# A change to a kernel

A Trainium2 kernel in raw Bass. Each change is traced through the code before it is run; then its result is given, and at the end why.

## The inputs

From the reference program:

~~~python
D_MODEL = 1024
BATCH = 1
SEQ = 256
DEPTH = 2
D_FF = 2816
EPS = 1e-6
FOURIER_GROUPS = 8
FOURIER_GROUP_DIM = 128
FOURIER_WIDTH = FOURIER_GROUPS * FOURIER_GROUP_DIM
DIL_PAIRS = ((128, 1), (512, 4), (2048, 16))
DIL_HEADS_PER_GROUP = 2
DIL_HEAD_DIM = 64
DIL_HEADS = DIL_HEADS_PER_GROUP * len(DIL_PAIRS)
DIL_WIDTH = DIL_HEADS * DIL_HEAD_DIM
DIL_OUT_WIDTH = DIL_HEADS_PER_GROUP * DIL_HEAD_DIM
DIFF_HEADS = 4
DIFF_HEAD_DIM = 64
DIFF_QK_WIDTH = DIFF_HEADS * 2 * DIFF_HEAD_DIM
DIFF_V_DIM = 2 * DIFF_HEAD_DIM
DIFF_V_WIDTH = DIFF_HEADS * DIFF_V_DIM
SUBLN_EPS = 1e-5
Q_BLOCK = 128
IN_WIDTH = FOURIER_WIDTH + 3 * DIL_WIDTH + 2 * DIFF_QK_WIDTH + DIFF_V_WIDTH
N_BRANCHES = 3
NUM_BUCKETS = 32
MAX_DISTANCE = 1024
N_BIAS_HEADS = DIL_HEADS + DIFF_HEADS
NEG_INF = -1e30
DEPTH_2 = 1
MOBA_HEADS = 8
MOBA_HEAD_DIM = 128
MOBA_WIDTH = MOBA_HEADS * MOBA_HEAD_DIM
MOBA_BLOCK = 256
MOBA_TOPK = 3
MOBA_QCHUNK = 32
ROPE_DIM = MOBA_HEAD_DIM // 4
ROPE_THETA = 500000.0
def setup_inputs(seed=0):
    out = dict(first_inputs(seed))
    for name, value in second_inputs(seed + 1).items():
        if name != "x":
            out[name + "_2"] = value
    return out
def setup_inputs(seed=0):
    import zlib
    import numpy as np
    out = dict(_drawn_inputs(seed))
    spreads = {}
    factors = {}
    for name, (base, spread) in spreads.items():
        noise = np.random.default_rng([zlib.crc32(name.encode()), seed]).standard_normal(out[name].shape)
        drawn = base * np.exp(spread * noise) if base else spread * noise
        out[name] = jnp.asarray(drawn.astype(out[name].dtype))
    for name, factor in factors.items():
        out[name] = (out[name] * factor).astype(out[name].dtype)
    return out
~~~

## The kernel

This version passes the check below. Parts that the changes do not touch are left out, as marked.

~~~python
import math
from contextlib import ExitStack
import concourse.bass as bass
from concourse import mybir
import numpy as np
F32 = mybir.dt.float32
U32 = mybir.dt.uint32
I32 = mybir.dt.int32
F32R = mybir.dt.float32r
ALU = mybir.AluOpType
ACT = mybir.ActivationFunctionType
AX = mybir.AxisListType
P = 128
TOK = 256
TT = TOK // P
D = 1024
DC = D // P
# ... lines 18 to 28 left out
DIL_GROUPS, DIL_SLOTS, DH = 3, 2, 64
DIFF_HEADS = 4
BIAS_HEADS = DIL_GROUPS * DIL_SLOTS + DIFF_HEADS
BUCKETS, MAX_DISTANCE = 32, 1024
QK_CHUNKS = 2 * DIL_GROUPS + 2 * DIFF_HEADS
# ... lines 34 to 45 stand in the diff
RANK = 16
ROT = 32
# ... lines 48 to 58 left out
PAIRS = DC // 2
CAP = 64
# ... lines 61 to 63 left out
FFN1, QK0, V10, V20, G0, OUT0, FFN2 = 0, 66, 80, 88, 96, 133, 141
# ... lines 65 to 80 left out
K_ID, K_ONES, K_EPS, KONST = 0, 128, 384, 392
# ... lines 82 to 91 left out
AT_BIAS, AT_RING, AT_UNITS, AT_HS, AT_REST = 4384, 9504, 21792, 29984, 34080
SBUF_BASE, SBUF_FLOATS = 16512, 53208
def build(nc, stream, experts, x_in, konst_in, ada_in, c_in, layer_in, lam_in, cols_in, relb_in, onehot_in, konst1_in,
          konst2_in, norm_in, bias_rows, out):
    with ExitStack() as ctx:
        def sb(name, at, shape, dt=F32):
# ... lines 98 to 101 left out
        def sem(name):
            return ctx.enter_context(nc.semaphore(name))
# ... lines 104 to 119 left out
        hs = sb("hs", AT_HS, [P, DC, 2, TOK], F32R)
# ... lines 121 to 136 left out
        qk = rest("qk", 4096, QK_CHUNKS, TOK)
        vc = rest("vc", 7680, TT, 512)
        vb = rest("vb", 8704, TT, 384)
        a_tok = rest("a_tok", 9472, TT, D)
        S = [rest(f"S{i}", 11520 + 768 * i, 768) for i in range(3)] + [rest("S3", 0, 768)]
        C_MAX, C_SUM, C_REC = (8, 10, 28, 18), (12, 14, 30, 20), (24, 26, 59, 22)
        PT = [rest("PT0", 13824, 768), rest("PT1", 14592, 768), rest("PT2", 1536, 768)]
        oc = rest("oc", 15360, DIFF_HEADS, TOK)
        ocs = rest("ocs", 16384, DIFF_HEADS, 2, TOK, dt=F32R)
        obs = rest("obs", 1024, 2, TOK, dt=F32R)
# ... lines 147 to 228 left out
        rtok = small[:, 16:18]
        osum = small[:, 48:56]
        ps = ctx.enter_context(nc.psum_tensor("ps", [P, 8, 512], F32))
        ident = konst[:, K_ID:K_ID + P]
# ... lines 233 to 240 left out
        before = konst2[:, K2_BEFORE:K2_BEFORE + P]
# ... lines 242 to 252 left out
        def level_banks(v):
            return 0 if v == RAW_LEVEL + 1 else 4 if v == len(LEVELS) else 2 * ((v + 1) % 2)
# ... lines 255 to 261 stand in the diff
        BIAS_BANKS = (5, 3, 4, 7)
        LAST_BANKS = ((6, 7), (2, 5))
# ... lines 264 to 281 left out
        rtok_ready, rtok_taken = sem("rtok_ready"), sem("rtok_taken")
        qk_ready = sem("qk_ready")
        qk_taken, gates_scaled = sem("qk_taken"), sem("gates_scaled")
        gate_ready, gate_moved, up_ready, up_moved = sem("gate_ready"), sem("gate_moved"), sem("up_ready"), sem("up_moved")
# ... lines 286 to 292 stand in the diff
        ob_ready, ob_hi, ob_taken = sem("ob_ready"), sem("ob_hi"), sem("ob_taken")
        oc_ready, oc_taken = sem("oc_ready"), sem("oc_taken")
# ... lines 295 to 497 left out
        def _(a):
            def round_unit(l, k, g=0):
                t, pos = place_of(l, k)
                if pos == 0:
                    a.wait_ge(tile_landed[t % RING], landed_count(t, g))
                behind = 3 if l < LAYERS and FFN2 <= k < FFN2 + 3 else 4
                a.wait_ge(unit_started, l * LU + g * 12 + (k + 6 - behind))
                nc.scalar.activation(u_hi[buffer_of(l, k)][:, :], raw_unit(l, k), ACT.Copy).then_inc(unit_hi, 1)
# ... lines 506 to 522 left out
            def root(q, eps, bank=SSUM):
                a.wait_ge(ssum_ready, q + 1)
                nc.scalar.activation(std[:, 0:TOK], ps[:, bank, 0:TOK], ACT.Sqrt, bias=eps_col[eps],
                                     scale=1.0 / D).then_inc(std_ready, 1)
# ... lines 527 to 590 left out
            def first_unit(k):
                if k > 0:
                    a.wait_ge(tile_landed[0], 16)
                nc.scalar.activation(u_hi[k][:, :], ring[:, 0, k * UNIT:(k + 1) * UNIT], ACT.Copy).then_inc(unit_hi, 1)
            def take_vec(g):
                a.wait_ge(vec_ready, g + 1)
                nc.scalar.activation(vecs[0:BIAS_HEADS, g, :], ps[0:BIAS_HEADS, VEC_BANKS[g], :], ACT.Copy).then_inc(vec_taken, 1)
# ... lines 598 to 607 left out
            for l in range(LAYERS):
                ffn(l, 0)
                round_x(l * 3 + 1, LP_MIX)
                def take_proj(r):
# ... lines 612 to 620 stand in the diff
                        n = 512 - half * P
                        nc.scalar.activation(a_tok[:, t, P + half * 512:P + half * 512 + n], ps[:, SECOND_VALUES[2 * half + t], 0:n],
                                             ACT.Copy, scale=f).then_inc(proj_taken, 1)
                round_unit(l, QK0 + 2)
                for r in range(QK_CHUNKS):
                    round_unit(l, QK0 + r + 3)
                    if r == 1:
                        root(l * 3 + 1, EPS1, FSUM)
                def exps(u):
                    a.wait_ge(max_ready, l * UNITS + u + 1)
                    cm, cs, su = C_MAX[u % 4], C_SUM[u % 4], S[u % 4]
                    if u < DIL_UNITS:
                        nc.scalar.activation(su[:, :], su[:, :], ACT.Exp, bias=small[:, cm:cm + 1], accum_out=small[:, cs:cs + 1]).then_inc(exp_ready, 1)
                    else:
                        for m in range(2):
                            half = su[:, m * TOK:(m + 1) * TOK]
                            e = nc.scalar.activation(half, half, ACT.Exp, bias=small[:, cm + m:cm + m + 1], accum_out=small[:, cs + m:cs + m + 1])
# ... lines 638 to 646 stand in the diff
                        a.wait_ge(lamdot_ready, l + 1)
                        nc.scalar.activation(small[:, 2:4], small[:, 0:2], ACT.Exp).then_inc(lamexp_ready, 1)
                    if c == 2:
                        exps(0)
                    if c == 3:
                        exps(1)
                    if c == 5:
# ... lines 654 to 681 stand in the diff
                    nc.scalar.activation(fsin[:, j % 2, :, 0:P - 1], pq[:, :, COSINES:TOK], ACT.Copy).then_inc(sines_taken, 1)
                def round_four(j):
                    a.wait_ge(four_made, l * (FOURIER_GROUPS // 2) + j + 1)
                    nc.scalar.activation(fours[:, 2 * j:2 * j + 2, 0, :], fraw[:, j % 2, :, :], ACT.Copy).then_inc(four_hi, 1)
                for g in range(FOURIER_GROUPS):
                    a.wait_ge(dft1_ready, l * FOURIER_GROUPS + g + 1)
                    nc.scalar.activation(dft1[:, g % 2, :], ps[:, 4 + g % 2, 0:TOK], ACT.Copy).then_inc(dft1_taken, 1)
                    if g == 0:
                        take_proj(PROJ - 1)
                    if g == 2:
                        a.wait_ge(ossum_ready, l + 1)
                        nc.scalar.activation(osum, osum, ACT.Sqrt, bias=eps_col[SUBLN_EPS], scale=1.0 / P).then_inc(ostd_ready, 1)
# ... lines 694 to 701 left out
                nc.scalar.activation(ocs[:, :, 0, :], ps[:, 0:2, :].rearrange("p a (b c) -> p (a b) c", c=TOK), ACT.Copy, scale=small[:, 6:7]).then_inc(oc_hi, 1)
                def round_merged(m):
                    a.wait_ge(merged_made, l * DC + m + 1)
                    nc.scalar.activation(ms[:, m, 0, :], mraw[:, m % 2, :], ACT.Copy).then_inc(merged_hi, 1)
# ... lines 706 to 762 left out
            def soft_half(i):
                part = gtmp[:, i * 512:(i + 1) * 512]
# ... lines 765 to 767 left out
                nc.scalar.activation(part, part, ACT.Exp, scale=-1.0).then_inc(sp_ready, 1)
            def exps2(u):
                a.wait_ge(max_ready, U0 + u + 1)
                for m, (lo, hi) in enumerate(((0, 128), (128, 384))):
                    cm, cs, part = C_MAX[u % 3] + m, C_SUM[u % 3] + m, mS[u % 3][:, lo:hi]
                    e = nc.scalar.activation(part, part, ACT.Exp, bias=small[:, cm:cm + 1], accum_out=small[:, cs:cs + 1])
                e.then_inc(exp_ready, 1)
            for u in range(HEADS + 3):
# ... lines 776 to 778 left out
                if 2 <= u < HEADS + 2:
                    a.wait_ge(pt_ready, U0 + u - 1)
                    nc.scalar.activation(mPT[:, u % 2, :], ps[:, 4, 0:384], ACT.Copy).then_inc(pt_taken, 1)
                if u >= 3:
                    a.wait_ge(oa_ready, u - 2)
                    nc.scalar.activation(oas[:, u - 3, 0, :], ps[:, 6 + (u - 3) % 2, 0:TOK], ACT.Copy).then_inc(oa_hi, 1)
# ... lines 785 to 792 left out
            def decay(v):
# ... lines 794 to 796 left out
                nc.scalar.activation(expd[:, :], gtmp[:, :], ACT.Exp, scale=1.0 / 16).then_inc(decay_ready, 1)
# ... lines 798 to 805 left out
            round_unit(L, GLA_UNITS[0][0] + 3)
# ... lines 807 to 810 left out
                    if n == 0:
                        decay(v + 1)
# ... lines 813 to 819 stand in the diff
            for i in range(OUTS):
                a.wait_ge(go_ready, i + 1)
                nc.scalar.activation(sq[:, 2 * i:2 * i + 2, :], ps[:, 4 + i, :].rearrange("p (a b) -> p a b", b=TOK), ACT.Square).then_inc(osq_ready, 1)
            def round_merged2(m):
                a.wait_ge(merged_made, L * DC + m + 1)
                nc.scalar.activation(ms2[:, m, 0, :], mraw2[:, m % 2, :], ACT.Copy).then_inc(merged_hi, 1)
# ... lines 826 to 832 left out
            def root_heads(i):
                a.wait_ge(ossum_ready, L + i + 1)
                nc.scalar.activation(std[:, i * 512:(i + 1) * 512], ps[:, i, :], ACT.Sqrt, bias=eps_col[EPS2], scale=1.0 / GLA_DV).then_inc(ostd_ready, 1)
            def round_go(i):
                a.wait_ge(go_made, i + 1)
                nc.scalar.activation(gos[:, 2 * i:2 * i + 2, 0, :], go[:, 2 * i:2 * i + 2, :], ACT.Copy).then_inc(go_hi, 1)
# ... lines 839 to 864 left out
            nc.scalar.activation(rlog[:, :], ps[:, 0, 0:TOK], ACT.Copy).then_inc(route_taken, 1)
# ... lines 866 to 878 left out
            for i, bank in enumerate((0, 7)):
                part = slice(i * CAP, (i + 1) * CAP)
# ... lines 881 to 947 left out
        def _(v):
            step = Steps(v, dve_step)
            L, Q = LAYERS, LAYERS * 3
            def low_unit(l, k, g=0):
                v.wait_ge(unit_hi, unit_count(l, k, g))
                b = buffer_of(l, k)
                nc.vector.tensor_tensor(u_lo[b][:, :], raw_unit(l, k), u_hi[b][:, :].bitcast(F32), ALU.subtract).then_inc(unit_lo, 1)
# ... lines 955 to 1069 left out
            def first_low(k):
                v.wait_ge(unit_hi, k + 1)
                nc.vector.tensor_tensor(u_lo[k][:, :], ring[:, 0, k * UNIT:(k + 1) * UNIT], u_hi[k][:, :].bitcast(F32), ALU.subtract).then_inc(unit_lo, 1)
# ... lines 1073 to 1081 left out
            for l in range(LAYERS):
# ... lines 1083 to 1085 left out
                for r in range(QK_CHUNKS):
# ... lines 1087 to 1098 left out
                    if r == 6:
                        v.wait_ge(rtok_ready, l + 1)
                        nc.vector.tensor_copy(rtok, ps[:, 7, 0:TOK].rearrange("p (a b) -> p a b", b=P)[:, :, 0]).then_inc(rtok_taken, 1)
# ... lines 1102 to 1106 left out
                def set_lambda():
# ... lines 1108 to 1110 left out
                    step(nc.vector.tensor_tensor(small[:, 4:5], small[:, 3:4], small[:, 5:6], ALU.subtract))
                def scores(u):
# ... lines 1113 to 1119 stand in the diff
                        bi = bias[:, head:head + 5:2, qt, :]
# ... lines 1121 to 1127 stand in the diff
                                                   op1=ALU.add).then_inc(scores_made, 1)
                    v.wait_ge(scores_made, l * UNITS + u + 1)
                    c = C_MAX[u % 4]
                    if u < DIL_UNITS:
                        op = nc.vector.tensor_reduce(small[:, c:c + 1], S[u % 4][:, :], AX.X, ALU.max, negate=True)
                    else:
                        op = nc.vector.tensor_reduce(small[:, c:c + 2], dst, AX.X, ALU.max, negate=True)
                    op.then_inc(max_ready, 1)
                def probs(u):
                    v.wait_ge(exp_ready, l * UNITS + u + 1)
                    cs, cr, su = C_SUM[u % 4], C_REC[u % 4], S[u % 4]
                    if u < DIL_UNITS:
                        step(nc.vector.reciprocal(small[:, cr:cr + 1], small[:, cs:cs + 1]))
                        op = nc.vector.tensor_scalar(su[:, :], su[:, :], small[:, cr:cr + 1], None, ALU.mult)
                    else:
                        step(nc.vector.reciprocal(small[:, cr:cr + 2], small[:, cs:cs + 2]))
                        step(nc.vector.tensor_scalar(su[:, TOK:512], su[:, TOK:512], small[:, cr + 1:cr + 2], small[:, 4:5], ALU.mult, ALU.mult))
                        op = nc.vector.scalar_tensor_tensor(out=su[:, 0:TOK], in0=su[:, 0:TOK], scalar=small[:, cr:cr + 1],
                                                            in1=su[:, TOK:512], op0=ALU.mult, op1=ALU.add)
                    op.then_inc(probs_ready, 1)
                for c in range(DC - 1):
                    low_unit(l, V10 + c + 3)
                    if c == 1:
                        v.wait_ge(bias_landed, TT * 16)
                        scores(0)
                    if c == 2:
                        scores(1)
                    if c == 3:
                        probs(0)
                    if c == 4:
                        scores(2)
# ... lines 1159 to 1177 stand in the diff
                    sines, dst = fsin[:, j % 2, :, 0:P - 1], fraw[:, j % 2, :, :]
                    nc.vector.tensor_copy(dst[:, :, 0:COSINES:P], cosines[:, :, 0:COSINES:P])
                    nc.vector.tensor_tensor(dst[:, :, 1:P], cosines[:, :, 1:P], sines, ALU.add)
                    nc.vector.tensor_tensor(dst[:, :, TOK - 1:P:-1], cosines[:, :, 1:P], sines, ALU.subtract).then_inc(four_made, 1)
                def low_four(j):
                    v.wait_ge(four_hi, l * (FOURIER_GROUPS // 2) + j + 1)
                    nc.vector.tensor_tensor(fours[:, 2 * j:2 * j + 2, 1, :], fraw[:, j % 2, :, :], fours[:, 2 * j:2 * j + 2, 0, :].bitcast(F32),
                                            ALU.subtract).then_inc(four_ready, 1)
                for hh in range(DIFF_HEADS):
                    v.wait_ge(oc_taken, l * DIFF_HEADS + hh + 1)
# ... lines 1188 to 1196 left out
                nc.vector.tensor_tensor(heads, heads, osum.unsqueeze(2).to_broadcast([P, 2 * DIFF_HEADS, P]), ALU.mult).then_inc(oc_made, 1)
# ... lines 1198 to 1208 left out
                nc.vector.scalar_tensor_tensor(out=ocs[:, :, 1, :], in0=oc_columns, scalar=small[:, 6:7], in1=ocs[:, :, 0, :].bitcast(F32),
                                               op0=ALU.mult, op1=ALU.subtract).then_inc(yc_ready, 1)
                def low_merged(m):
                    v.wait_ge(merged_hi, l * DC + m + 1)
                    nc.vector.tensor_tensor(ms[:, m, 1, :], mraw[:, m % 2, :], ms[:, m, 0, :].bitcast(F32), ALU.subtract).then_inc(merged_ready, 1)
# ... lines 1214 to 1316 left out
            for u in range(HEADS + 4):
# ... lines 1318 to 1328 left out
                if 1 <= u <= HEADS:
                    w = u - 1
                    cs, cr, su = C_SUM[w % 3], C_REC[w % 3], mS[w % 3]
# ... lines 1332 to 1628 left out
        def _(pe):
# ... lines 1630 to 1641 left out
            def products(dst, hi, lo, x_hi, x_lo, first, last, begin=False):
                mm = mm_(dst, hi, x_hi, start=first, stop=False, skip_group_check=True)
                if begin:
                    mm.then_inc(unit_started, 1)
                mm_(dst, hi, x_lo, start=False, stop=False, skip_group_check=True)
                return mm_(dst, lo, x_hi, start=False, stop=last, skip_group_check=True)
            def unit(l, k, g=0):
                pe.wait_ge(unit_lo, unit_count(l, k, g))
                b = buffer_of(l, k)
                return u_hi[b], u_lo[b]
            def project(l, k, dst, src, g=0, n=DC, h_count=None):
                hi, lo = unit(l, k, g)
# ... lines 1654 to 1659 left out
            def project_wide(l, k, bank, src, g=0, h_count=None):
                hi, lo = unit(l, k, g)
# ... lines 1662 to 1670 left out
            def project_two(l, k, bank, h_count):
                first, second = unit(l, k), unit(l, k + 1)
                for b in range(OUTS):
                    pe.wait_ge(h_ready, h_count + b)
                    for i, (hi, lo) in enumerate((first, second)):
                        for c in (2 * b, 2 * b + 1):
                            cs = slice(c * P, (c + 1) * P)
                            mm = products(ps[:, bank, i * TOK:(i + 1) * TOK], hi[:, cs], lo[:, cs], hs[:, c, 0, :], hs[:, c, 1, :], i == c == 0, c == DC - 1,
                                          begin=c == (0 if i == 0 else DC - 2))
                return mm
            def gate_and_up(l, k, h_count):
                first, second = unit(l, k), unit(l, k + 1)
                for b in range(OUTS):
                    pe.wait_ge(h_ready, h_count + b)
                    for i, (hi, lo) in enumerate((first, second)):
                        for c in (2 * b, 2 * b + 1):
                            cs = slice(c * P, (c + 1) * P)
# ... lines 1688 to 1693 left out
            def project_tok(l, k, c, banks, widths, last, h_count=None):
                hi, lo = unit(l, k)
                if h_count is not None:
                    pe.wait_ge(h2_ready, h_count)
                for half, n in enumerate(widths):
                    cs = slice(half * 512, half * 512 + n)
                    for t in range(TT):
                        ts = slice(t * P, (t + 1) * P)
                        dst = ps[:, banks[2 * half + t], 0:n]
                        mm = mm_(dst, hs[:, c, 0, ts], hi[:, cs], start=c == 0, stop=False, skip_group_check=True)
                        if half == 0 and t == 0:
                            mm.then_inc(unit_started, 1)
                        mm_(dst, hs[:, c, 0, ts], lo[:, cs], start=False, stop=False, skip_group_check=True)
                        mm = mm_(dst, hs[:, c, 1, ts], hi[:, cs], start=False, stop=last, skip_group_check=True)
                        if last:
                            mm.then_inc(proj_ready, 1)
            def ffn(l, f):
# ... lines 1711 to 1718 left out
                def down_bank(i, k, b, g=0, first=False, last=False, begin=False):
                    a = (i - 1) % 4
                    hi, lo = unit(l, k, g)
                    for m in (2 * b, 2 * b + 1):
                        cs = slice(m * P, (m + 1) * P)
# ... lines 1724 to 1781 left out
            for l in range(LAYERS):
                ffn(l, 0)
                project_two(l, QK0, 0, l * 12 + 5).then_inc(qk_ready, 1)
                for r in range(1, QK_CHUNKS // 2):
                    if r >= 4:
                        pe.wait_ge(qk_taken, l * (QK_CHUNKS // 2) + r - 3)
                    project(l, QK0 + 2 * r, ps[:, r % 4, 0:TOK], hs)
                    if r == 1:
                        sum_partitions(l * 3 + 1, FSUM)
                    project(l, QK0 + 2 * r + 1, ps[:, r % 4, TOK:2 * TOK], hs).then_inc(qk_ready, 1)
                    if r == 2:
                        pe.wait_ge(rstd_ready, l * 3 + 2)
                        for t in range(TT):
# ... lines 1795 to 1809 stand in the diff
                    else:
                        pe.wait_ge(scores_made, l * UNITS + DIL_SLOTS)
                    for g in range(DIL_GROUPS):
                        for half in range(DIL_SLOTS):
                            rows = slice(half * DH, (half + 1) * DH)
                            mm = mm_(ps[:, 2 * half + g // 2, g % 2 * TOK:(g % 2 + 1) * TOK], qk[rows, g, qt * P:(qt + 1) * P],
                                     qk[rows, DIL_GROUPS + g, :], start=True, stop=True)
                            if g == DIL_GROUPS - 1:
# ... lines 1818 to 1827 stand in the diff
                    hh, qt = divmod(u - DIL_UNITS, TT)
                    if qt == 0 and hh == 0:
                        pe.wait_ge(ob_taken, l + 1)
                    if qt == 0 and hh >= 1:
                        pe.wait_ge(oc_taken, l * DIFF_HEADS + hh)
                    for i in range(2):
                        mm = mm_(ps[:, 6, qt * P:(qt + 1) * P], PT[u % 3][:, i * P:(i + 1) * P], vc[:, i, hh * P:(hh + 1) * P],
                                 start=i == 0, stop=i == 1)
                    if qt == 1:
                        mm.then_inc(oc_ready, 1)
                def paired_values(qt):
                    pe.wait_ge(pt_taken, l * UNITS + DIL_SLOTS * (qt + 1))
                    for i in range(6):
                        for half in range(DIL_SLOTS):
                            hd = 2 * (i // 2) + half
                            mm = mm_(ps[half * DH:(half + 1) * DH, 6, qt * P:(qt + 1) * P], vb[:, i % 2, hd * DH:(hd + 1) * DH],
# ... lines 1844 to 1872 stand in the diff
                    j, half = divmod(g, 2)
                    if half == 0 and j >= 2:
# ... lines 1875 to 1880 left out
                for g in range(FOURIER_GROUPS):
                    if g >= 2:
                        pe.wait_ge(dft1_taken, l * FOURIER_GROUPS + g - 1)
# ... lines 1884 to 1892 stand in the diff
                    if g >= 1:
                        dft_channels(g - 1)
                    if g == 5:
                        pe.wait_ge(oc_made, l + 1)
                        for i in range(2 * DIFF_HEADS):
                            mm = nc.tensor.transpose(ps[:, i // 4, i % 4 * P:(i % 4 + 1) * P], oc[:, i // 2, i % 2 * P:(i % 2 + 1) * P], ident)
# ... lines 1899 to 1910 left out
                for m in range(DC):
# ... lines 1912 to 1925 left out
                    branch(m, 33, ps[:, b0 + 3, 0:TOK], ocs, DIFF_HEADS).then_inc(ys_ready, 1)
                pe.wait_ge(merged_made, l * DC + DC - 1)
                def out_part(m, part, begin):
                    hi, lo = unit(l, OUT0 + m)
# ... lines 1930 to 1942 left out
                        mm.then_inc(out_ready, 1)
# ... lines 1944 to 1950 stand in the diff
            mm_(ps[:, SSUM, 0:TOK], ones, sqsum[:, :], start=True, stop=True).then_inc(ssum_ready, 1)
            pe.wait_ge(konst2_landed, 16)
# ... lines 1953 to 1971 stand in the diff
            def soft_inputs(i):
                for hh in (2 * i, 2 * i + 1):
                    mm = mm_(ps[:, 5, hh % 2 * TOK:(hh % 2 + 1) * TOK], glaw[:, hh * P:(hh + 1) * P], glow[0:RANK, :], start=True, stop=True)
                mm.then_inc(z_ready, 1)
            for u in range(HEADS + 3):
                if u < HEADS:
                    if u >= 2:
                        pe.wait_ge(scores_made, U0 + u - 1)
# ... lines 1980 to 1982 left out
                    mm_(ps[:, u % 2, 0:P], q[:, 0:P], k[:, 0:P], start=True, stop=True)
# ... lines 1984 to 1990 stand in the diff
                if 2 <= u < HEADS + 2:
                    pe.wait_ge(probs_ready, U0 + u - 1)
                    if u >= 3:
                        pe.wait_ge(pt_taken, U0 + u - 2)
                    for i in range(3):
# ... lines 1996 to 2002 stand in the diff
                    soft_inputs(1)
                if u >= 3:
# ... lines 2005 to 2011 stand in the diff
                    pt = mPT[:, hd % 2, :]
# ... lines 2013 to 2015 left out
            def gate_unit(k):
                if k < GV0:
                    j, half = divmod(k - GR0, 2)
# ... lines 2019 to 2031 stand in the diff
                for t in range(TT):
                    for hh in range(GLA_HEADS):
                        mm = mm_(ps[:, level_banks(v) + t, hh * P:(hh + 1) * P], k[:, hh, t * P:(t + 1) * P], q[:, hh, t * P:(t + 1) * P],
                                 start=True, stop=True)
                    mm.then_inc(lev_ready, 1)
            def gates_and_moba(m, part):
                k, b0 = (SG0 + 3 * m if m < 2 else SG0 + 4 * m) + part, 2 + 2 * (m % 2)
                if part < 2:
                    mm = project(L, k, ps[:, b0, part * TOK:(part + 1) * TOK], hs)
                    if part:
# ... lines 2042 to 2048 stand in the diff
                for k in GLA_UNITS[i]:
# ... lines 2050 to 2052 left out
                if i == 0:
                    for hh in range(GLA_HEADS):
                        mm = mm_(ps[:, 2, hh * P:(hh + 1) * P], k[:, hh, 0:P], q[:, hh, P:TOK], start=True, stop=True)
                    mm.then_inc(lev_ready, 1)
                else:
# ... lines 2058 to 2068 stand in the diff
                o = ps[:, 4 + c // 2, c % 2 * TOK:(c % 2 + 1) * TOK]
                vs = [gv[:, t, c * P:(c + 1) * P] for t in range(TT)]
                mm_(o[:, 0:P], vs[0], acc[:, 0, hh, :], start=True, stop=True)
                mm_(o[:, P:TOK], vs[0], off[:, hh, :], start=True, stop=False)
                mm = mm_(o[:, P:TOK], vs[1], acc[:, 1, hh, :], start=False, stop=True)
                if c % 2:
                    mm.then_inc(go_ready, 1)
            def gla_branch(m, k):
                hi, lo = unit(L, k)
                for c in range(DC):
# ... lines 2079 to 2081 left out
                    mm = products(ps[:, 3 + 2 * (m % 2), TOK:2 * TOK], hi[:, b], lo[:, b], gos[:, c, 0, :], gos[:, c, 1, :], c == 0, c == DC - 1,
                                  begin=c == 0)
                mm.then_inc(ys_ready, 1)
            for hh in range(GLA_HEADS):
                pe.wait_ge(osq_ready, hh + 1)
# ... lines 2087 to 2104 left out
            for m in range(DC):
                hi, lo = unit(L, SOUT0 + m)
# ... lines 2107 to 2140 left out
            def rows(half, bank):
# ... lines 2142 to 2213 left out
            def back(n, t, b, banks=(6, 7)):
# ... lines 2215 to 2219 left out
                for h in range(2):
                    rows = slice(h * CAP, (h + 1) * CAP)
# ... lines 2222 to 2242 left out
            def bias_sums():
# ... lines 2244 to 2247 left out
                for i in range(2 * TT):
                    rows = slice(32 * i, 32 * i + EXPERTS)
# ... lines 2250 to 2313 left out
    half = ROT // 2
# ... lines 2315 to 2332 left out
    half = BUCKETS // 2
# ... lines 2334 to 2415 left out
    for half in range(2):
# ... lines 2417 to 2454 left out
    rows = nc.dram_tensor("bias_rows", (BIAS_HEADS, P, VEC), F32, kind="Internal").ap()
# ... lines 2456 to 2459 left out
~~~

## The check

Each version is built for the chip and then run in the instruction-level simulator with its race detector on. The run must end, and the outputs must be finite and agree with the reference within bounds. A version can fail by a data race, a semaphore race, a deadlock, NaN or inf, wrong values, a read of memory that it has not written, or a refusal by the build. The simulator fills memory that was never written with NaN and refuses most reads of bytes that still belong to an earlier tile.

## Change 1, to the kernel above

~~~diff
--- before.py
+++ after.py
@@ -34,12 +34,11 @@
 UNITS = DIL_SLOTS * TT + DIFF_HEADS * TT
 DIL_UNITS = DIL_SLOTS * TT
 EARLY_LOGITS = (0, 3)
-SPLIT_AT = {3: (2,), 4: (3,), 5: (4,), 6: (5,), 7: (6,), 8: (7,), 9: (8, 9), 10: (10,)}
-VALUES_AT = {4: (0,), 5: (1,), 6: (2,), 7: (3,), 8: (4,), 9: (5, 6), 10: (7,)}
 FOURIER_GROUPS = 8
 MERGE_BLOCKS = 3 * DC + DC + 1 + DIFF_HEADS
 VEC = 2 * TOK
 PROJ = 4 + 4
+TAKEN = PROJ - TT
 OUTS = DC // 2
 HEADS = 8
 GLA_HEADS, GLA_DV = 4, 256
@@ -255,7 +254,7 @@
         def level_mask(i):
             return konst2[:, K2_LEVEL + i * P:K2_LEVEL + (i + 1) * P]
         SSUM, DOWN = 2, 4
-        FIRST_VALUES, SECOND_VALUES = (4, 5, 6, 7), (2, 3, 5, 7)
+        FIRST_VALUES, SECOND_VALUES, PT_BANKS = (4, 5, 6, 7), (2, 3, 5, 7), (0, 2, 4, 4)
         VEC_BANKS = (2, 3, 4, 5)
         FSUM = 7
         SECOND_OUT = (0, 1, 6, 7)
@@ -286,7 +285,7 @@
         gu_scaled, silu_ready, act_ready = sem("gu_scaled"), sem("silu_ready"), sem("act_ready")
         act_made = sem("act_made")
         down_done = sem("down_done")
-        proj_ready, proj_taken = sem("proj_ready"), sem("proj_taken")
+        proj_ready, proj_taken, vc_taken = sem("proj_ready"), sem("proj_taken"), sem("vc_taken")
         logits_ready, scores_made, max_ready = sem("logits_ready"), sem("scores_made"), sem("max_ready")
         exp_ready, probs_ready = sem("exp_ready"), sem("probs_ready")
         pt_ready, pt_taken = sem("pt_ready"), sem("pt_taken")
@@ -612,9 +611,7 @@
                     a.wait_ge(proj_ready, l * PROJ + r + 1)
                     half, t = divmod(r % 4, 2)
                     f = rtok[:, t:t + 1]
-                    if r < 2:
-                        nc.scalar.activation(vc[:, t, :], ps[:, 4 + t, :], ACT.Copy, scale=f).then_inc(proj_taken, 1)
-                    elif r < 4:
+                    if r < 4:
                         nc.scalar.activation(vb[:, t, :], ps[:, 6 + t, 0:384], ACT.Copy, scale=f)
                         nc.scalar.activation(a_tok[:, t, 0:P], ps[:, 6 + t, 384:512], ACT.Copy, scale=f).then_inc(proj_taken, 1)
                     else:
@@ -638,9 +635,11 @@
                         e.then_inc(exp_ready, 1)
                 def take_pt(u):
                     a.wait_ge(pt_ready, l * UNITS + u + 1)
-                    n = 768 if u < DIL_UNITS else 256
-                    nc.scalar.activation(PT[u % 3][:, 0:n], ps[:, 4:6, :].rearrange("p a b -> p (a b)")[:, 0:n],
-                                         ACT.Copy).then_inc(pt_taken, 1)
+                    if u < DIL_UNITS:
+                        b = PT_BANKS[u]
+                        nc.scalar.activation(PT[u % 3][:, :], ps[:, b:b + 2, :].rearrange("p a b -> p (a b)")[:, 0:768], ACT.Copy).then_inc(pt_taken, 1)
+                    else:
+                        nc.scalar.activation(PT[u % 3][:, 0:TOK], ps[:, 4, 0:TOK], ACT.Copy).then_inc(pt_taken, 1)
                 for c in range(DC - 1):
                     round_unit(l, V10 + c + 3)
                     if c == 0:
@@ -654,28 +653,51 @@
                         exps(2)
                     if c == 6:
                         exps(3)
+                        take_pt(0)
                 a.wait_ge(bias_landed, TT * 16)
                 a.wait_ge(rtok_taken, l + 1)
-                for r in range(4):
-                    take_proj(r)
-                for u in range(UNITS + 1):
-                    if u < UNITS:
-                        take_pt(u)
-                    if u + 4 < UNITS:
-                        exps(u + 4)
-                    for c in SPLIT_AT.get(u, ()):
-                        round_unit(l, V20 + c)
-                    if u == UNITS - 1:
-                        for r in range(4, PROJ - 1):
-                            take_proj(r)
-                    w = u - 1
-                    if w == DIL_UNITS - 1:
-                        a.wait_ge(ob_ready, l + 1)
-                        nc.scalar.activation(obs[:, 0, :], ps[:, 6, 0:TOK], ACT.Copy).then_inc(ob_hi, 1)
-                    if w >= DIL_UNITS and w % 2 == 1:
-                        hh = (w - DIL_UNITS) // 2
-                        a.wait_ge(oc_ready, l * DIFF_HEADS + hh + 1)
-                        nc.scalar.activation(oc[:, hh, :], ps[:, 6, 0:TOK], ACT.Copy).then_inc(oc_taken, 1)
+                def take_oc(hh):
+                    a.wait_ge(oc_ready, l * DIFF_HEADS + hh + 1)
+                    nc.scalar.activation(oc[:, hh, :], ps[:, 6, 0:TOK], ACT.Copy).then_inc(oc_taken, 1)
+                round_unit(l, V20 + 2)
+                take_proj(2)
+                take_pt(1)
+                take_proj(3)
+                take_pt(2)
+                exps(4)
+                take_pt(3)
+                exps(5)
+                a.wait_ge(ob_ready, l + 1)
+                nc.scalar.activation(obs[:, 0, :], ps[:, 6, 0:TOK], ACT.Copy).then_inc(ob_hi, 1)
+                round_unit(l, V20 + 3)
+                take_pt(4)
+                exps(6)
+                take_pt(5)
+                round_unit(l, V20 + 4)
+                exps(7)
+                take_oc(0)
+                round_unit(l, V20 + 5)
+                take_pt(6)
+                exps(8)
+                take_pt(7)
+                round_unit(l, V20 + 6)
+                exps(9)
+                take_oc(1)
+                take_pt(8)
+                round_unit(l, V20 + 7)
+                exps(10)
+                take_pt(9)
+                exps(11)
+                round_unit(l, V20 + 8)
+                take_oc(2)
+                take_pt(10)
+                round_unit(l, V20 + 9)
+                take_pt(11)
+                take_proj(4)
+                take_proj(5)
+                take_proj(6)
+                take_oc(3)
+                round_unit(l, V20 + 10)
                 def take_sines(j):
                     a.wait_ge(dft2_ready, l * (FOURIER_GROUPS // 2) + j + 1)
                     pq = ps[:, 2 + j % 2, :].rearrange("p (a b) -> p a b", b=TOK)
@@ -813,7 +835,7 @@
             for i in range(4):
                 take_tok(21 + i, 4 + i, gv[:, i % 2, i // 2 * 512:i // 2 * 512 + 512])
             for i in range(OUTS):
-                a.wait_ge(proj_taken, L * PROJ + 18 + i)
+                a.wait_ge(proj_taken, L * TAKEN + 18 + i)
                 nc.scalar.activation(gr[:, 2 * i:2 * i + 2, :], gr[:, 2 * i:2 * i + 2, :], ACT.Silu)
             nc.scalar.activation(small[:, 36:37], one_col, ACT.Sqrt)
             round_unit(L, SG0 + 3)
@@ -1113,7 +1135,7 @@
                     v.wait_ge(logits_ready, l * UNITS + u + 1)
                     if u >= 4:
                         v.wait_ge(pt_ready, l * UNITS + u - 3)
-                    b = 2 * (u % 2) if u < DIL_UNITS + 2 else 0
+                    b = 2 * (u % 2)
                     if u < DIL_UNITS:
                         qt, head = divmod(u, DIL_SLOTS)
                         lo = ps[:, b:b + 2, :].rearrange("p a b -> p (a b)")[:, 0:768].rearrange("p (a b) -> p a b", b=TOK)
@@ -1121,7 +1143,7 @@
                         dst = S[u % 4][:, :].rearrange("p (a b) -> p a b", b=TOK)
                     else:
                         hh, qt = divmod(u - DIL_UNITS, TT)
-                        lo = ps[:, b:b + 2, 0:TOK]
+                        lo = ps[:, u % 2, :].rearrange("p (a b) -> p a b", b=TOK)
                         bi = bias[:, 6 + hh, qt, :].unsqueeze(1).to_broadcast([P, 2, TOK])
                         dst = S[u % 4][:, 0:512].rearrange("p (a b) -> p a b", b=TOK)
                     nc.vector.scalar_tensor_tensor(out=dst, in0=lo, scalar=DH ** -0.5, in1=bi, op0=ALU.mult,
@@ -1159,19 +1181,40 @@
                     if c == 5:
                         scores(3)
                         probs(1)
-                    if c == 6:
-                        probs(2)
+                v.wait_ge(rtok_taken, l + 1)
+                for t in range(TT):
+                    v.wait_ge(proj_ready, l * PROJ + t + 1)
+                    nc.vector.tensor_scalar(vc[:, t, :], ps[:, 4 + t, :], rtok[:, t:t + 1], None, ALU.mult).then_inc(vc_taken, 1)
+                probs(2)
                 set_lambda()
-                for u in range(UNITS):
-                    if u + 4 < UNITS:
-                        scores(u + 4)
-                    if u == DIL_UNITS + 1:
-                        v.wait_ge(ob_hi, l + 1)
-                        nc.vector.tensor_tensor(obs[:, 1, :], ps[:, 6, 0:TOK], obs[:, 0, :].bitcast(F32), ALU.subtract).then_inc(ob_taken, 1)
-                    if u + 3 < UNITS:
-                        probs(u + 3)
-                    for c in SPLIT_AT.get(u, ()):
-                        low_unit(l, V20 + c)
+                scores(4)
+                probs(3)
+                scores(5)
+                low_unit(l, V20 + 2)
+                probs(4)
+                probs(5)
+                v.wait_ge(ob_hi, l + 1)
+                nc.vector.tensor_tensor(obs[:, 1, :], ps[:, 6, 0:TOK], obs[:, 0, :].bitcast(F32), ALU.subtract).then_inc(ob_taken, 1)
+                scores(6)
+                low_unit(l, V20 + 3)
+                scores(7)
+                probs(6)
+                low_unit(l, V20 + 4)
+                probs(7)
+                scores(8)
+                low_unit(l, V20 + 5)
+                scores(9)
+                probs(8)
+                low_unit(l, V20 + 6)
+                probs(9)
+                scores(10)
+                low_unit(l, V20 + 7)
+                scores(11)
+                probs(10)
+                probs(11)
+                low_unit(l, V20 + 8)
+                low_unit(l, V20 + 9)
+                low_unit(l, V20 + 10)
                 def combine_four(j):
                     v.wait_ge(sines_taken, l * (FOURIER_GROUPS // 2) + j + 1)
                     cosines = ps[:, 2 + j % 2, :].rearrange("p (a b) -> p a b", b=TOK)
@@ -1795,15 +1838,17 @@
                             mm = nc.tensor.transpose(ps[:, 7, t * P:(t + 1) * P], rstd[:, t * P:(t + 1) * P], ident)
                         mm.then_inc(rtok_ready, 1)
                 pe.wait_ge(rtok_taken, l + 1)
-                def logits(u):
-                    pe.wait_ge(scores_made, l * UNITS + (u - 1 if u <= DIL_UNITS + 1 else u))
-                    b = 2 if u == DIL_UNITS + 1 else 0
-                    hh, qt = divmod(u - DIL_UNITS, TT)
-                    for m in range(2):
+                def head_logits(hh):
+                    if hh == 0:
+                        pe.wait_ge(pt_taken, l * UNITS + 1)
+                    else:
+                        pe.wait_ge(scores_made, l * UNITS + DIL_UNITS + TT * hh)
+                    for qt, m in ((0, 0), (1, 1), (0, 1), (1, 0)):
                         rows = slice(m * DH, (m + 1) * DH)
-                        mm = mm_(ps[:, b + m, 0:TOK], qk[rows, 2 * DIL_GROUPS + hh, qt * P:(qt + 1) * P],
+                        mm = mm_(ps[:, qt, m * TOK:(m + 1) * TOK], qk[rows, 2 * DIL_GROUPS + hh, qt * P:(qt + 1) * P],
                                  qk[rows, 2 * DIL_GROUPS + DIFF_HEADS + hh, :], start=True, stop=True)
-                    mm.then_inc(logits_ready, 1)
+                        if m != qt:
+                            mm.then_inc(logits_ready, 1)
                 def paired_logits(qt):
                     if qt == 0:
                         pe.wait_ge(qk_taken, (l + 1) * (QK_CHUNKS // 2))
@@ -1818,10 +1863,15 @@
                                 mm.then_inc(logits_ready, 1)
                 def transposes(u):
                     pe.wait_ge(probs_ready, l * UNITS + u + 1)
-                    if u >= 1:
+                    if u < 2:
+                        pe.wait_ge(scores_made, l * UNITS + u + 3)
+                    elif u == 2:
+                        pe.wait_ge(vc_taken, (l + 1) * TT)
+                    else:
                         pe.wait_ge(pt_taken, l * UNITS + u)
                     for i in range(6 if u < DIL_UNITS else 2):
-                        mm = nc.tensor.transpose(ps[:, 4 + i // 4, i % 4 * P:(i % 4 + 1) * P], S[u % 4][:, i * P:(i + 1) * P], ident)
+                        b = PT_BANKS[u] if u < DIL_UNITS else 4
+                        mm = nc.tensor.transpose(ps[:, b + i // 4, i % 4 * P:(i % 4 + 1) * P], S[u % 4][:, i * P:(i + 1) * P], ident)
                     mm.then_inc(pt_ready, 1)
                 def weighted_values(u):
                     pe.wait_ge(pt_taken, l * UNITS + u + 1)
@@ -1844,29 +1894,67 @@
                                      PT[(DIL_SLOTS * qt + half) % 3][:, i * P:(i + 1) * P], start=i == 0, stop=i == 5)
                     if qt == TT - 1:
                         mm.then_inc(ob_ready, 1)
+                def second_values(c, half, tiles=range(TT)):
+                    hi, lo = unit(l, V20 + c)
+                    n = (512, 384)[half]
+                    cs = slice(half * 512, half * 512 + n)
+                    for t in tiles:
+                        ts = slice(t * P, (t + 1) * P)
+                        mm = products(ps[:, SECOND_VALUES[2 * half + t], 0:n], hs[:, c, 0, ts], hs[:, c, 1, ts], hi[:, cs], lo[:, cs], c == 0, c == DC - 1,
+                                      begin=half == 0 and t == 0)
+                        if c == DC - 1:
+                            mm.then_inc(proj_ready, 1)
                 for c in range(DC):
                     project_tok(l, V10 + c, c, FIRST_VALUES, (512, 512), c == DC - 1)
                     if c in EARLY_LOGITS:
                         paired_logits(EARLY_LOGITS.index(c))
-                pe.wait_ge(proj_taken, l * PROJ + 2)
-                logits(DIL_UNITS)
-                for u in range(UNITS + 1):
-                    if u < UNITS:
-                        transposes(u)
-                    if u == 0:
-                        logits(DIL_UNITS + 1)
-                    if u == 1:
-                        pe.wait_ge(proj_taken, l * PROJ + 4)
-                    if u in (2, 4):
-                        paired_values(u // 2 - 1)
-                    if u == 4:
-                        pe.wait_ge(scores_made, l * UNITS + DIL_UNITS + 2)
-                    for c in VALUES_AT.get(u, ()):
-                        project_tok(l, V20 + c, c, SECOND_VALUES, (512, 384), c == DC - 1)
-                    if u >= 2 and u + DIL_UNITS < UNITS:
-                        logits(u + DIL_UNITS)
-                    if u > DIL_UNITS:
-                        weighted_values(u - 1)
+                    if c == DC - 2:
+                        transposes(0)
+                transposes(1)
+                head_logits(0)
+                transposes(2)
+                pe.wait_ge(pt_taken, l * UNITS + 2)
+                second_values(0, 0)
+                pe.wait_ge(proj_taken, l * TAKEN + 2)
+                paired_values(0)
+                transposes(3)
+                second_values(0, 1, (1,))
+                pe.wait_ge(pt_taken, l * UNITS + DIL_UNITS)
+                second_values(0, 1, (0,))
+                paired_values(1)
+                head_logits(1)
+                second_values(1, 0)
+                second_values(1, 1)
+                transposes(4)
+                second_values(2, 0)
+                transposes(5)
+                second_values(2, 1)
+                weighted_values(4)
+                head_logits(2)
+                second_values(3, 0)
+                weighted_values(5)
+                second_values(3, 1)
+                transposes(6)
+                second_values(4, 0)
+                transposes(7)
+                second_values(4, 1)
+                weighted_values(6)
+                head_logits(3)
+                second_values(5, 0)
+                weighted_values(7)
+                second_values(5, 1)
+                transposes(8)
+                second_values(6, 0)
+                transposes(9)
+                second_values(6, 1)
+                weighted_values(8)
+                second_values(7, 0)
+                weighted_values(9)
+                transposes(10)
+                second_values(7, 1)
+                transposes(11)
+                weighted_values(10)
+                weighted_values(11)
                 pe.wait_ge(konst1_landed, 16)
                 def dft_channels(g):
                     pe.wait_ge(dft1_taken, l * FOURIER_GROUPS + g + 1)
@@ -1884,9 +1972,9 @@
                     if g == 0:
                         pe.wait_ge(pt_taken, l * UNITS + UNITS)
                     if g == 1:
-                        pe.wait_ge(proj_taken, l * PROJ + PROJ - 1)
+                        pe.wait_ge(proj_taken, (l + 1) * TAKEN - 1)
                     if g == 5:
-                        pe.wait_ge(proj_taken, l * PROJ + PROJ)
+                        pe.wait_ge(proj_taken, (l + 1) * TAKEN)
                     for t in range(TT):
                         mm = mm_(ps[:, 4 + g % 2, 0:TOK], a_tok[:, t, g * P:(g + 1) * P], dseq[:, t, :], start=t == 0, stop=t == TT - 1)
                     mm.then_inc(dft1_ready, 1)
@@ -1944,7 +2032,7 @@
                 ffn(l, 1)
             L, Q = LAYERS, LAYERS * 3
             sums(Q)
-            R0 = L * PROJ
+            R0, T0 = L * PROJ, L * TAKEN
             for c in range(DC):
                 project_tok(L, c, c, FIRST_VALUES, (512, 512), c == DC - 1, h_count=c + 1)
             pe.wait_ge(sqsum_ready, Q)
@@ -1953,19 +2041,19 @@
             def turn_quad(i):
                 if i >= 2:
                     pe.wait_ge(roped, i - 1)
-                pe.wait_ge(proj_taken, R0 + 6 + 2 * i)
+                pe.wait_ge(proj_taken, T0 + 6 + 2 * i)
                 for s in range(ROPE_QUARTERS):
                     rows = slice(s * ROT, (s + 1) * ROT)
                     mm = mm_(ps[rows, 4 + i % 2, 0:TOK], rotT[rows, :], mqk[rows, ROPE_QUARTERS * i + s, :], start=True, stop=True)
                 mm.then_inc(rot_ready, 1)
             for p in range(8):
                 if p >= 4:
-                    pe.wait_ge(proj_taken, R0 + 4 + p - 3)
+                    pe.wait_ge(proj_taken, T0 + 4 + p - 3)
                 project(L, MQK0 + 2 * p, ps[:, p % 4, 0:TOK], hs)
                 project(L, MQK0 + 2 * p + 1, ps[:, p % 4, TOK:2 * TOK], hs).then_inc(proj_ready, 1)
                 if p in (2, 4, 6):
                     turn_quad(p // 2 - 1)
-            pe.wait_ge(proj_taken, R0 + 4 + 7)
+            pe.wait_ge(proj_taken, T0 + 4 + 7)
             project(L, LOW0, ps[:, 6, 0:TOK], hs).then_inc(proj_ready, 1)
             turn_quad(3)
             U0 = L * UNITS
@@ -1984,7 +2072,7 @@
                     mm_(ps[:, u % 2, P:3 * P], q[:, P:TOK], k, start=True, stop=True).then_inc(logits_ready, 1)
                     j, half = divmod(u, 2)
                     if half == 0:
-                        pe.wait_ge(proj_taken, R0 + (11, 12, 14, 15)[j])
+                        pe.wait_ge(proj_taken, T0 + (11, 12, 14, 15)[j])
                     mm = project(L, GQK0 + u, ps[:, 2 + j % 2, half * TOK:(half + 1) * TOK], hs)
                     if half:
                         mm.then_inc(proj_ready, 1)
@@ -1996,7 +2084,7 @@
                         mm = nc.tensor.transpose(ps[:, 4, i * P:(i + 1) * P], mS[(u - 2) % 3][:, i * P:(i + 1) * P], ident)
                     mm.then_inc(pt_ready, 1)
                 if u == 4:
-                    pe.wait_ge(proj_taken, R0 + 13)
+                    pe.wait_ge(proj_taken, T0 + 13)
                     soft_inputs(0)
                 if u == 6:
                     pe.wait_ge(zb_ready, 1)
@@ -2005,7 +2093,7 @@
                     hd = u - 3
                     pe.wait_ge(pt_taken, U0 + hd + 1)
                     if hd == 0:
-                        pe.wait_ge(proj_taken, R0 + 13)
+                        pe.wait_ge(proj_taken, T0 + 13)
                     if hd >= 2:
                         pe.wait_ge(oa_taken, hd - 1)
                     vs = [mv[:, t, hd * P:(hd + 1) * P] for t in range(TT)]
@@ -2019,13 +2107,13 @@
                     if half == 0 and j == 1:
                         pe.wait_ge(zb_ready, 2)
                     if half == 0 and j >= 2:
-                        pe.wait_ge(proj_taken, R0 + 17 + j - 1)
+                        pe.wait_ge(proj_taken, T0 + 17 + j - 1)
                     mm = project(L, k, ps[:, 4 + j % 2, half * TOK:(half + 1) * TOK], hs)
                     if half:
                         mm.then_inc(proj_ready, 1)
                 else:
                     if k == GV0:
-                        pe.wait_ge(proj_taken, R0 + 21)
+                        pe.wait_ge(proj_taken, T0 + 21)
                         pe.wait_ge(oa_taken, HEADS)
                     project_tok(L, k, k - GV0, FIRST_VALUES, (512, 512), k == GV0 + DC - 1)
             def level(v, q, k):
@@ -2042,7 +2130,7 @@
                         mm.then_inc(gates_ready, 1)
                 else:
                     project(L, k, ps[:, b0 + 1, 0:TOK], oas)
-            pe.wait_ge(proj_taken, R0 + 17)
+            pe.wait_ge(proj_taken, T0 + 17)
             level(RAW_LEVEL + 1, gqk[:, 0:GLA_HEADS, :], gqk[:, GLA_HEADS:, :])
             gate_unit(GR0)
             for i in range(len(LEVELS) + 1):
@@ -2058,11 +2146,11 @@
                     if i < len(LEVELS):
                         pe.wait_ge(lev_taken, i + 1 if i < 3 else level_count(i - 2))
                     else:
-                        pe.wait_ge(proj_taken, R0 + 23)
+                        pe.wait_ge(proj_taken, T0 + 23)
                     level(i, q, k)
             pe.wait_ge(lev_taken, level_count(len(LEVELS) - 2))
             gates_and_moba(0, 0)
-            pe.wait_ge(proj_taken, R0 + 25)
+            pe.wait_ge(proj_taken, T0 + 25)
             pe.wait_ge(lev_taken, level_count(len(LEVELS)))
             for c in range(DC):
                 hh = c // 2
~~~

### Trace

1. Hunks in order.
- Constants: SPLIT_AT and VALUES_AT removed; `TAKEN = PROJ - TT` = 6.
- `PT_BANKS = (0, 2, 4, 4)` added.
- New semaphore vc_taken.
- Scalar take_proj loses the vc copy (r<2) and two proj_taken increments per layer.
- Scalar take_pt reads banks PT_BANKS[u], +1 for u<4, else bank 4.
- Scalar loop unrolled by hand.
- Scalar tail wait: L*TAKEN.
- Vector scores(u>=4) reads bank u%2 as two halves.
- Vector takes over the vc copy from banks 4, 5; loop unrolled.
- PE head_logits writes banks 0, 1.
- PE transposes: new waits and banks.
- PE second_values added; loop unrolled.
- dft and tail proj_taken waits rebased to TAKEN and T0.

2. Counts per layer. UNITS = 12, DIL_UNITS = 4. proj_taken: take_proj 2, 3, 4, 5, 6 and 7 (at g==0) = 6 = TAKEN. PE `l*TAKEN+2` means r=2, 3; `(l+1)*TAKEN-1` means through r=6. proj_ready: 4 from project_tok, 4 from second_values(7,·), in bank order 2, 3, 5, 7, matching `SECOND_VALUES[2*half+t]` for r=4..7. logits_ready: 4 + 4×2 = 12. scores, probs, exps, take_pt and transposes each cover 0..11 once. unit_started: `begin` fires once per V20 unit. The unprinted tail increments after take_tok keep their offsets above T0; those lines are left out.

3. second_values operands. `products(dst, hs0, hs1, hi, lo, ...)` binds hi=hs0, lo=hs1, x_hi=hi, x_lo=lo: hs0·hi (start at c==0), hs0·lo, hs1·hi. These are the three terms of project_tok. Each group owns its bank, and no other start lands in 2, 3, 5, 7 while open: transposes u>=3 use bank 4 only from u=4, values use 6, logits 0 and 1.

4. Early transposes. transposes(0) follows project_tok c=6, writes banks 0, 1 (i//4 = 0, 1). scores(2) read banks 0, 1; the wait `scores_made >= u+3 = 3` closes it. transposes(1) writes 2, 3 after scores_made 4, scores(3). transposes(2) writes 4, 5 after `vc_taken >= 2`, the vector copies. transposes(3) waits pt_taken 3, take_pt(2). FIRST_VALUES banks 4–7 are not touched by the first two.

5. second_values first trips. (0,0) writes 2, 3 after `pt_taken >= 2` (take_pt(1) read them). (0,1,(1,)) writes bank 7 after proj_taken 2, take_proj(3). (0,1,(0,)) writes bank 5 after pt_taken 4, take_pt(3). paired_values(0) writes bank 6 after take_proj(2).

6. PT slots. take_pt(3) overwrites PT0, read by paired_values(0); it waits on pt_ready 4 from transposes(3), issued after those matmuls. The Trainium skill, "PSUM — Partial Sum Buffer", states that matmuls complete in program order. take_pt(4) into PT1 follows head_logits(1) and paired_values(1) likewise; take_pt(5) PT2 as well. take_pt(7) into PT1 follows weighted_values(4). vc is read by weighted_values after the vc_taken wait on the same queue. S[u%4] reuse keeps `pt_ready >= u-3`.

7. Bank 6. weighted_values(4) waits ob_taken; 6, 8, 10 wait oc_taken hh. Does the qt==1 write meet a take_oc read? take_oc(hh) waits oc_ready from qt==1, so it comes later.

8. Deadlock, early part. transposes(0) needs probs(0) (vector c==3) and scores(2) (c==4), which need low units up to V10+7, issued by scalar at c=4 with unit_started bound k+2 well behind PE. take_pt(0) at scalar c==6 follows round_unit(V10+9) and exps(3). round_unit(k) needs units through k-4 started if the offset 6 counts six earlier units, so V10+5: met. exps(3) needs scores(3) at vector c==5 after low_unit(V10+8): met. Vector low_unit(V10+9) then waits proj_ready 1, from c=7, whose unit is ready. transposes(1) needs probs(1), done at c==5. transposes(2) needs probs(2) after the vc copies. scores(4) needs head_logits(0), which needs take_pt(0). No cycle.

9. Deadlock, later part. Scalar take_pt(3) needs transposes(3), probs(3) after scores(4): free. Vector probs(4), probs(5) need exps(4), exps(5), which need scores 4, 5. ob_hi needs paired_values(1), after second_values(0): unit V20 is ready. round_unit(V20+3) precedes take_pt(4); transposes(5) needs take_pt(4), second_values(2,0) needs low(V20+2), early. scores(6) needs head_logits(1) and pt_ready 3. scores(8) needs head_logits(2), after weighted_values(4), needing take_pt(5)? No, pt_taken 5, take_pt(4). second_values(3,0) needs low(V20+3), before scores(7). second_values(7,0) needs low(V20+7), after scores(10), needing head_logits(3) and pt_ready 7. transposes(10) needs probs(10), exps(10), scalar after take_pt(8). take_oc(2) needs weighted_values(9). round_unit(V20+9) needs V20+5 started. take_oc(3) follows take_proj(6), proj_ready 7 from second_values(7,1). The chain runs through.

10. Unit buffers. round_unit(k) overwrites a buffer once unit k-4+... has started. Previously all matmuls of a unit were contiguous; now halves are split, but every matmul of unit c still precedes the first of unit c+1 on PE, so "next unit started" still implies the earlier unit finished. buffer_of is left out.

11. head_logits waits. hh=0 writes banks 0, 1 after pt_taken 1, take_pt(0). hh=1 waits scores_made 6 (scores 4, 5); hh=2 waits 8; hh=3 waits 10. Layout: bank qt, columns m*256, read by scores as `ps[:, u % 2, :]` with qt = (u-4)%2 = u%2. Values match.

12. head_logits order. Four matmuls: (qt0,m0) rows 0:64 bank 0; (qt1,m1) rows 64:128 bank 1; (qt0,m1) rows 64:128 bank 0, increments; (qt1,m0) rows 0:64 bank 1, increments. The first increment releases scores(qt0) reading bank 0; the fourth matmul writes bank 1 only. Each start clears bits, not data, and nothing accumulates.

13. Row tiles in one bank. Rows 0:64 and 64:128 are different row tiles (K=64). The Trainium skill, "PSUM — Partial Sum Buffer", states that different row tiles may not write one bank at the same time, that software must synchronise them, and that such writes raise a collision. Before the change bank b+m held one row tile; paired_logits keeps half in banks 2*half, 2*half+1. Now bank 0 gets matmul 1 (rows 0:64) and matmul 3 (rows 64:128), all 128 partitions; bank 1 gets matmul 2 (rows 64:128) and matmul 4 (rows 0:64). No wait lies between them. Is queue order enough? The Trainium skill, "TensorE: Matmul & The Clock Gate", states that matmuls in different row groups run concurrently, starting and ending in order. Matmul 3 shares a row group with 2, so it follows 2, which ends after 1: that pair may be apart in practice. Matmul 4 follows 1 in its row group and can start as 1 ends, while 2, started slightly after 1, still writes bank 1, though in-order start places it behind 3. That implicit chain is timing in the array, not a semaphore; no printed line orders either pair.

14. Weighing. Counts, bank handovers and progress close. The open item is step 13: two row tiles writing one bank × quadrant with no semaphore, first met in head_logits(0) of layer 0. It occurs on every schedule, ahead of any value comparison. The interleaved order could be accepted through the same-row-group chain, which leaves real room for a pass. The forecast is a PSUM bank conflict reported as a data race.

Verdict before the run: it fails with a data race (chance of passing: 45 in 100).

### Result

The version failed with a data race.

~~~text
PsumBankConflict: PSUM bank conflict (core 0): PE WRITE(ps) and the earlier PE WRITE(ps) both use PSUM bank 0, partitions 0-31, and nothing orders them: the earlier instruction is PE instruction #1720 and engine PE is only synchronized with PE instructions through #1701. PSUM collision: two Tensor Engine matmuls from different row tiles (stationary operands at SBUF partitions 0 and 64, tiling mode 64x128) write the same PSUM bank quadrant (partitions 0-127 and 0-127) without ordering. The PE array runs different row tiles of one tiling mode concurrently; on trn2 this is NRT error 1004 (PSUM_COLLISION) at 4 or more fp32 columns per matmul and silently wrong sums at 1-2 columns.
Prior Instruction I-9744 :  PE Matmult wait:S[pt_taken]>=1 out=[dt.float32@ps_set:[[4096, 128], [1, 256]]] in=[dt.float32@qk_88_set+2560:[[3584, 64], [1, 256]], dt.float32@qk_88_set+1536:[[3584, 64], [1, 128]]] start_tensor_calc=True stop_tensor_calc=True tile_size=(64, 128) tile_position=(0, 0) 
Current Instruction I-9746 :  PE Matmult out=[dt.float32@ps_set+256:[[4096, 128], [1, 256]]] in=[dt.float32@qk_88_set+231936:[[3584, 64], [1, 256]], dt.float32@qk_88_set+230912:[[3584, 64], [1, 128]]] start_tensor_calc=True stop_tensor_calc=True tile_size=(64, 128) tile_position=(64, 0)  update:S[logits_ready]++1
~~~

## Trying a fix

Step 13 found it: the message's I-9744 is matmul 1 of head_logits(0), rows from 0, and I-9746 is matmul 3, rows from 64. Both write bank 0, unordered. The destination `ps[:, qt, m * TOK:(m + 1) * TOK]` set it off. Each bank needs one row tile, and scores must then wait for both query tiles.

~~~diff
--- before.py
+++ after.py
@@ -1133,5 +1133,5 @@
                     step(nc.vector.tensor_tensor(small[:, 4:5], small[:, 3:4], small[:, 5:6], ALU.subtract))
                 def scores(u):
-                    v.wait_ge(logits_ready, l * UNITS + u + 1)
+                    v.wait_ge(logits_ready, l * UNITS + (u + 1 if u < DIL_UNITS else u + 2 - u % 2))
                     if u >= 4:
                         v.wait_ge(pt_ready, l * UNITS + u - 3)
@@ -1144,5 +1144,5 @@
                     else:
                         hh, qt = divmod(u - DIL_UNITS, TT)
-                        lo = ps[:, u % 2, :].rearrange("p (a b) -> p a b", b=TOK)
+                        lo = ps[:, 0:2, qt * TOK:(qt + 1) * TOK]
                         bi = bias[:, 6 + hh, qt, :].unsqueeze(1).to_broadcast([P, 2, TOK])
                         dst = S[u % 4][:, 0:512].rearrange("p (a b) -> p a b", b=TOK)
@@ -1846,5 +1846,5 @@
                     for qt, m in ((0, 0), (1, 1), (0, 1), (1, 0)):
                         rows = slice(m * DH, (m + 1) * DH)
-                        mm = mm_(ps[:, qt, m * TOK:(m + 1) * TOK], qk[rows, 2 * DIL_GROUPS + hh, qt * P:(qt + 1) * P],
+                        mm = mm_(ps[:, m, qt * TOK:(qt + 1) * TOK], qk[rows, 2 * DIL_GROUPS + hh, qt * P:(qt + 1) * P],
                                  qk[rows, 2 * DIL_GROUPS + DIFF_HEADS + hh, :], start=True, stop=True)
                         if m != qt:
~~~

Bank m now holds only row tile m. Both scores of head 0 wait for count 6, the fourth matmul, so the vector read cannot meet a PE write in banks 0 and 1. The next head still waits for both scores, and no increment changes, so no wait lacks its source. The read keeps shape [P, 2, TOK]. The risk is a hidden fault in the reordered loop or a left-out line; the printed handovers recount cleanly. Chance of passing: 85 in 100.

The patched version passed the check.

The run confirms that bank m with row tile m alone passes the check; the patched version was not run on a chip. The patch cures the fault. It gives up the change's one bank per query tile and an overlap: the first scores of a head could start before the fourth matmul, and now wait for all four. The other printed groups of 64-row matmuls, in `paired_logits`, already keep one row tile per bank.

## Why change 1 failed

The deciding rule is the one that step 13 takes from the skill's PSUM page, and the message repeats it: different row tiles of one tiling mode must not write one bank at once in the same 32-partition quadrant, even at disjoint columns, and software must synchronise them. Each of these matmuls writes all four quadrants. Before the change `ps[:, b + m, 0:TOK]` gave each row tile its own bank.

On a chip an overlap at 256 columns would raise error 1004. Whether the matmul issued in between keeps the two apart is not run.

The trace in hindsight. Step 13 decided the case, and what it found holds: both row tiles share banks 0 and 1 with no semaphore between them.

Step 13 softened the pair that was reported, matmuls 1 and 3 in bank 0, with "may be apart in practice". That chain through the shared row group was a guess. The result settles step 14's doubt: the checker accepts no such chain.

The second pair it named, matmuls 2 and 4 in bank 1, was never reported, since the run stopped at the first. In the patched version neither pair is left, because each bank holds one row tile.

Step 2 (tail increments) and step 10 (`buffer_of`) rested on left-out lines. Step 8 guessed the meaning of the offset 6, and step 9 used the same bound. On that guess `k + 6 - behind` with `behind` 4 asks only for units through k-5, so their k-4 does not follow from it; the true need is stronger, units through k-3, and their conclusions stand.

To carry over. When a change packs the outputs of matmuls from different row tiles into a shared PSUM bank, list the row tile, bank and quadrants of each matmul. Give row tiles whose outputs share a quadrant their own banks, and let a reader of several banks wait for the last write of the group to any of them. Between row tiles of one tiling mode, queue order does not supply this, and the check accepts no interleaving without a wait or an explicit drain in its place.
